# Expert stage: gelu buffers widened from two to four, scratch layout enlarged, and the tail of each ACT and DVE turn reordered

A Trainium2 kernel in raw Bass, reviewed for correctness before it was run.

## The reference

~~~python
import math
import jax, jax.numpy as jnp
from jax import lax
import numpy as np
D_MODEL = 1024
BATCH = 1
SEQ = 512
DEPTH = 2
DEC_BATCH = 8
DEC_SEQ = 4
PAST_LEN = 2048
PAGE_SIZE = 128
N_GLA = (DEPTH + 1) // 2
N_MLA = DEPTH // 2
ALPHA = (2.0 * DEPTH) ** 0.25
BETA = (8.0 * DEPTH) ** -0.25
LN_EPS = 1e-5
RMS_EPS = 1e-6
NEG_INF = -1e30
GLA_HEADS = 4
GLA_DK = D_MODEL // 2 // GLA_HEADS
GLA_DV = D_MODEL // GLA_HEADS
GLA_GATE_RANK = 16
GLA_TAU = 16.0
GLA_CHUNK = 64
GLA_IN = 2 * GLA_HEADS * GLA_DK + 2 * GLA_HEADS * GLA_DV + GLA_GATE_RANK
MLA_HEADS = D_MODEL // 128
MLA_D_NOPE = 128
MLA_D_ROPE = 64
MLA_D_V = 128
MLA_Q_LORA = 3 * D_MODEL // 4
MLA_KV_LORA = D_MODEL // 4
MLA_IN = MLA_Q_LORA + MLA_KV_LORA + MLA_D_ROPE
ROPE_THETA = 10000.0
Q_BLOCK = 128
PEER_HEADS = 8
PEER_N_KEYS = 128
PEER_N_EXPERTS = PEER_N_KEYS ** 2
PEER_TOPK = 16
PEER_D_QUERY = 256
PEER_BLOCK = 128
kernel_name = 'hybrid_gla_mla_peer_step'
def _standardize(x):
    xf = x.astype(jnp.float32)
    mu = jnp.mean(xf, axis=-1, keepdims=True)
    var = jnp.mean(jnp.square(xf - mu), axis=-1, keepdims=True)
    return (xf - mu) * lax.rsqrt(var + LN_EPS)
def layer_norm(x, g, b):
    return (_standardize(x) * g.astype(jnp.float32) + b.astype(jnp.float32)).astype(x.dtype)
def rms_norm(x, g):
    xf = x.astype(jnp.float32)
    y = xf * lax.rsqrt(jnp.mean(jnp.square(xf), axis=-1, keepdims=True) + RMS_EPS)
    return (y * g.astype(jnp.float32)).astype(x.dtype)
def rope_angles(pos):
    half = MLA_D_ROPE // 2
    inv_freq = ROPE_THETA ** (-jnp.arange(half, dtype=jnp.float32) / half)
    return pos.astype(jnp.float32)[:, None] * inv_freq[None, :]
def apply_rope(x, ang):
    half = x.shape[-1] // 2
    xf = x.astype(jnp.float32)
    x1, x2 = xf[..., :half], xf[..., half:]
    c, s = jnp.cos(ang), jnp.sin(ang)
    return jnp.concatenate([x1 * c - x2 * s, x1 * s + x2 * c], axis=-1).astype(x.dtype)
def gla_recurrence(q, k, v, g, s0):
    B, T, H, DK = q.shape
    DV = v.shape[-1]
    C = math.gcd(T, GLA_CHUNK)
    N = T // C
    f32 = jnp.float32
    q, k, v, g = (a.astype(f32).reshape(B, N, C, H, a.shape[-1]) for a in (q, k, v, g))
    b = jnp.cumsum(g, axis=2)
    b_last = b[:, :, -1]
    qd = q * jnp.exp(b)
    kd = k * jnp.exp(-b)
    ke = k * jnp.exp(b_last[:, :, None] - b)
    causal = jnp.tril(jnp.ones((C, C), dtype=bool))
    att = jnp.where(causal, jnp.einsum('bnthk,bnshk->bnhts', qd, kd), 0.0)
    o_intra = jnp.einsum('bnhts,bnshv->bnthv', att, v)
    d_state = jnp.einsum('bnshk,bnshv->bnhkv', ke, v)
    def step(s, inp):
        log_decay, ds = inp
        return jnp.exp(log_decay)[..., None] * s + ds, s
    s_fin, s_start = lax.scan(step, s0.astype(f32),
                              (jnp.swapaxes(b_last, 0, 1), jnp.swapaxes(d_state, 0, 1)))
    o_inter = jnp.einsum('bnthk,nbhkv->bnthv', qd, s_start)
    return (o_intra + o_inter).reshape(B, T, H, DV), s_fin
def gla_mixer(h, s0, w_in, w_g2, b_g, norm_g, w_o):
    B, T, _ = h.shape
    hk, hv = GLA_HEADS * GLA_DK, GLA_HEADS * GLA_DV
    q, k, v, r, gl = jnp.split(h @ w_in, [hk, 2 * hk, 2 * hk + hv, 2 * hk + 2 * hv], axis=-1)
    log_a = jax.nn.log_sigmoid((gl @ w_g2 + b_g).astype(jnp.float32)) / GLA_TAU
    heads = lambda a: a.reshape(B, T, GLA_HEADS, -1)
    o, s_fin = gla_recurrence(heads(q) * (GLA_DK ** -0.5), heads(k), heads(v), heads(log_a), s0)
    o = (_standardize(o) * norm_g.astype(jnp.float32)).astype(h.dtype).reshape(B, T, hv)
    return (o * jax.nn.silu(r)) @ w_o, s_fin.astype(s0.dtype)
def latent_attention(q_lat, q_rope, k_lat, k_rope, q_pos, k_pos):
    B, T, H, DC = q_lat.shape
    qb = math.gcd(T, Q_BLOCK)
    nb = T // qb
    scale = (MLA_D_NOPE + MLA_D_ROPE) ** -0.5
    def block(args):
        ql, qr, qp = args
        s = (jnp.einsum('bqhc,bkc->bhqk', ql, k_lat).astype(jnp.float32)
             + jnp.einsum('bqhr,bkr->bhqk', qr, k_rope).astype(jnp.float32)) * scale
        s = jnp.where(k_pos[None, :] <= qp[:, None], s, NEG_INF)
        p = jax.nn.softmax(s, axis=-1).astype(k_lat.dtype)
        return jnp.einsum('bhqk,bkc->bqhc', p, k_lat)
    split = lambda a: jnp.swapaxes(a.reshape(B, nb, qb, H, a.shape[-1]), 0, 1)
    out = lax.map(block, (split(q_lat), split(q_rope), q_pos.reshape(nb, qb)))
    return jnp.swapaxes(out, 0, 1).reshape(B, T, H, DC)
def mla_mixer(h, past_ckv, past_kr, w_in, g_q, g_kv, w_uq, w_uk, w_uv, w_o):
    B, T, _ = h.shape
    P = past_ckv.shape[1]
    cq, ckv, kr = jnp.split(h @ w_in, [MLA_Q_LORA, MLA_Q_LORA + MLA_KV_LORA], axis=-1)
    q = (rms_norm(cq, g_q) @ w_uq).reshape(B, T, MLA_HEADS, MLA_D_NOPE + MLA_D_ROPE)
    q_nope, q_rope = q[..., :MLA_D_NOPE], q[..., MLA_D_NOPE:]
    pos = P + jnp.arange(T, dtype=jnp.int32)
    ang = rope_angles(pos)
    q_rope = apply_rope(q_rope, ang[None, :, None, :])
    kr = apply_rope(kr, ang[None])
    ckv = rms_norm(ckv, g_kv)
    q_lat = jnp.einsum('bthn,chn->bthc', q_nope, w_uk)
    keys_c = jnp.concatenate([past_ckv.astype(ckv.dtype), ckv], axis=1)
    keys_r = jnp.concatenate([past_kr.astype(kr.dtype), kr], axis=1)
    o_lat = latent_attention(q_lat, q_rope, keys_c, keys_r, pos,
                             jnp.arange(P + T, dtype=jnp.int32))
    o = jnp.einsum('bthc,chv->bthv', o_lat, w_uv).reshape(B, T, MLA_HEADS * MLA_D_V)
    return o @ w_o, ckv, kr
def peer(h, w_q, sub_k1, sub_k2, emb_u, emb_v):
    B, T, D = h.shape
    n = B * T
    x = h.reshape(n, D)
    q = _standardize((x @ w_q).reshape(n, PEER_HEADS, PEER_D_QUERY))
    half = PEER_D_QUERY // 2
    s1 = jnp.einsum('nhd,kd->nhk', q[..., :half], sub_k1.astype(jnp.float32))
    s2 = jnp.einsum('nhd,kd->nhk', q[..., half:], sub_k2.astype(jnp.float32))
    v1, i1 = lax.top_k(s1, PEER_TOPK)
    v2, i2 = lax.top_k(s2, PEER_TOPK)
    n_cand = PEER_TOPK * PEER_TOPK
    cand_s = (v1[..., :, None] + v2[..., None, :]).reshape(n, PEER_HEADS, n_cand)
    cand_i = (i1[..., :, None] * PEER_N_KEYS + i2[..., None, :]).reshape(n, PEER_HEADS, n_cand)
    top_s, top_j = lax.top_k(cand_s, PEER_TOPK)
    expert = jnp.take_along_axis(cand_i, top_j, axis=-1)
    gate = jax.nn.softmax(top_s, axis=-1).astype(h.dtype)
    blk = math.gcd(n, PEER_BLOCK)
    nb = n // blk
    def block(args):
        xb, eb, gb = args
        act = jax.nn.gelu(jnp.einsum('nd,nhkd->nhk', xb, emb_u[eb]), approximate=False) * gb
        return jnp.einsum('nhk,nhkd->nd', act, emb_v[eb])
    out = lax.map(block, (x.reshape(nb, blk, D),
                          expert.reshape(nb, blk, PEER_HEADS, PEER_TOPK),
                          gate.reshape(nb, blk, PEER_HEADS, PEER_TOPK)))
    return out.reshape(B, T, D)
def trunk(x, c, gla_init, mla_past, p):
    new_gla, new_ckv, new_kr = [], [], []
    cond = jax.nn.silu(c)
    for l in range(DEPTH):
        j = l // 2
        mod = (cond @ p['ada_w'][l] + p['ada_b'][l])[:, None, :]
        shift1, scale1, gate1, shift2, scale2, gate2 = jnp.split(mod, 6, axis=-1)
        hm = x * (1 + scale1) + shift1
        if l % 2 == 0:
            out, s_fin = gla_mixer(hm, gla_init[j], p['gla_w_in'][j], p['gla_w_g2'][j],
                                   p['gla_b_g'][j], p['gla_norm_g'][j], p['gla_w_o'][j])
            new_gla.append(s_fin)
        else:
            out, ckv, kr = mla_mixer(hm, mla_past[j][0], mla_past[j][1], p['mla_w_in'][j],
                                     p['mla_g_q'][j], p['mla_g_kv'][j], p['mla_w_uq'][j],
                                     p['mla_w_uk'][j], p['mla_w_uv'][j], p['mla_w_o'][j])
            new_ckv.append(ckv)
            new_kr.append(kr)
        x = layer_norm(ALPHA * x + gate1 * out, p['ln_g'][l, 0], p['ln_b'][l, 0])
        hf = x * (1 + scale2) + shift2
        ffn = peer(hf, p['peer_w_q'][l], p['peer_k1'][l], p['peer_k2'][l],
                   p['peer_u'][l], p['peer_v'][l])
        x = layer_norm(ALPHA * x + gate2 * ffn, p['ln_g'][l, 1], p['ln_b'][l, 1])
    return x, jnp.stack(new_gla), jnp.stack(new_ckv), jnp.stack(new_kr)
def setup_inputs(seed: int = 0) -> dict:
    key = jax.random.key(seed)
    ks = jax.random.split(key, 29)
    def nrm(k, shape, scale=1.0):
        return jax.random.normal(k, shape, jnp.float32) * scale
    n_pages = PAST_LEN // PAGE_SIZE
    n_pool = (DEC_BATCH * n_pages * 5) // 4
    hk, hv = GLA_HEADS * GLA_DK, GLA_HEADS * GLA_DV
    v_cols = jnp.ones((GLA_IN,), jnp.float32).at[2 * hk:2 * hk + hv].set(BETA)
    page_table = jax.random.permutation(ks[7], n_pool)[:DEC_BATCH * n_pages]
    page_table = page_table.reshape(DEC_BATCH, n_pages).astype(jnp.int32)
    d = D_MODEL
    return {
        'x_prompt': nrm(ks[0], (BATCH, SEQ, d)),
        'x_sample': nrm(ks[1], (DEC_BATCH, DEC_SEQ, d)),
        'c_prompt': nrm(ks[2], (BATCH, d)),
        'c_sample': nrm(ks[3], (DEC_BATCH, d)),
        'cache_ckv': nrm(ks[4], (N_MLA, n_pool, PAGE_SIZE, MLA_KV_LORA)),
        'cache_krope': nrm(ks[5], (N_MLA, n_pool, PAGE_SIZE, MLA_D_ROPE)),
        'state_gla': nrm(ks[6], (N_GLA, DEC_BATCH, GLA_HEADS, GLA_DK, GLA_DV), 0.5),
        'page_table': page_table,
        'ada_w': nrm(ks[8], (DEPTH, d, 6 * d), d ** -0.5),
        'ada_b': nrm(ks[9], (DEPTH, 6 * d), 0.02),
        'ln_g': 1.0 + nrm(ks[10], (DEPTH, 2, d), 0.02),
        'ln_b': nrm(ks[11], (DEPTH, 2, d), 0.02),
        'gla_w_in': nrm(ks[12], (N_GLA, d, GLA_IN), d ** -0.5) * v_cols,
        'gla_w_g2': nrm(ks[13], (N_GLA, GLA_GATE_RANK, hk), GLA_GATE_RANK ** -0.5),
        'gla_b_g': nrm(ks[14], (N_GLA, hk), 0.1),
        'gla_norm_g': 1.0 + nrm(ks[15], (N_GLA, GLA_DV), 0.02),
        'gla_w_o': nrm(ks[16], (N_GLA, hv, d), BETA * hv ** -0.5),
        'mla_w_in': nrm(ks[17], (N_MLA, d, MLA_IN), d ** -0.5),
        'mla_g_q': 1.0 + nrm(ks[18], (N_MLA, MLA_Q_LORA), 0.02),
        'mla_g_kv': 1.0 + nrm(ks[19], (N_MLA, MLA_KV_LORA), 0.02),
        'mla_w_uq': nrm(ks[20], (N_MLA, MLA_Q_LORA, MLA_HEADS * (MLA_D_NOPE + MLA_D_ROPE)), MLA_Q_LORA ** -0.5),
        'mla_w_uk': nrm(ks[21], (N_MLA, MLA_KV_LORA, MLA_HEADS, MLA_D_NOPE), MLA_KV_LORA ** -0.5),
        'mla_w_uv': nrm(ks[22], (N_MLA, MLA_KV_LORA, MLA_HEADS, MLA_D_V), BETA * MLA_KV_LORA ** -0.5),
        'mla_w_o': nrm(ks[23], (N_MLA, MLA_HEADS * MLA_D_V, d), BETA * (MLA_HEADS * MLA_D_V) ** -0.5),
        'peer_w_q': nrm(ks[24], (DEPTH, d, PEER_HEADS * PEER_D_QUERY), d ** -0.5),
        'peer_k1': nrm(ks[25], (DEPTH, PEER_N_KEYS, PEER_D_QUERY // 2), (PEER_D_QUERY // 2) ** -0.5),
        'peer_k2': nrm(ks[26], (DEPTH, PEER_N_KEYS, PEER_D_QUERY // 2), (PEER_D_QUERY // 2) ** -0.5),
        'peer_u': nrm(ks[27], (DEPTH, PEER_N_EXPERTS, d), d ** -0.5),
        'peer_v': nrm(ks[28], (DEPTH, PEER_N_EXPERTS, d), BETA),
    }
def reference(x_prompt, x_sample, c_prompt, c_sample, cache_ckv, cache_krope, state_gla,
              page_table, ada_w, ada_b, ln_g, ln_b, gla_w_in, gla_w_g2, gla_b_g, gla_norm_g,
              gla_w_o, mla_w_in, mla_g_q, mla_g_kv, mla_w_uq, mla_w_uk, mla_w_uv, mla_w_o,
              peer_w_q, peer_k1, peer_k2, peer_u, peer_v):
    p = dict(ada_w=ada_w, ada_b=ada_b, ln_g=ln_g, ln_b=ln_b, gla_w_in=gla_w_in,
             gla_w_g2=gla_w_g2, gla_b_g=gla_b_g, gla_norm_g=gla_norm_g, gla_w_o=gla_w_o,
             mla_w_in=mla_w_in, mla_g_q=mla_g_q, mla_g_kv=mla_g_kv, mla_w_uq=mla_w_uq,
             mla_w_uk=mla_w_uk, mla_w_uv=mla_w_uv, mla_w_o=mla_w_o, peer_w_q=peer_w_q,
             peer_k1=peer_k1, peer_k2=peer_k2, peer_u=peer_u, peer_v=peer_v)
    dt = x_prompt.dtype
    bp = x_prompt.shape[0]
    gla_zero = [jnp.zeros((bp, GLA_HEADS, GLA_DK, GLA_DV), dt) for _ in range(N_GLA)]
    no_past = [(jnp.zeros((bp, 0, MLA_KV_LORA), dt), jnp.zeros((bp, 0, MLA_D_ROPE), dt))
               for _ in range(N_MLA)]
    y_prompt, gla_prompt, ckv_prompt, krope_prompt = trunk(x_prompt, c_prompt, gla_zero, no_past, p)
    bs, n_pages = page_table.shape
    past = [(cache_ckv[j][page_table].reshape(bs, n_pages * PAGE_SIZE, MLA_KV_LORA),
             cache_krope[j][page_table].reshape(bs, n_pages * PAGE_SIZE, MLA_D_ROPE))
            for j in range(N_MLA)]
    gla_past = [state_gla[j] for j in range(N_GLA)]
    y_sample, gla_sample, ckv_sample, krope_sample = trunk(x_sample, c_sample, gla_past, past, p)
    return (y_prompt, y_sample, gla_prompt, gla_sample, ckv_prompt, krope_prompt, ckv_sample, krope_sample)
_drawn_inputs = setup_inputs
def setup_inputs(seed=0):
    import zlib
    import numpy as np
    out = dict(_drawn_inputs(seed))
    spreads = {}
    factors = {'cache_ckv': 5.674,
     'cache_krope': 8.0,
     'gla_norm_g': 3.27,
     'mla_g_q': 8.0,
     'mla_g_kv': 2.827,
     'mla_w_uq': 2.813,
     'mla_w_uk': 3.135}
    for name, (base, spread) in spreads.items():
        noise = np.random.default_rng([zlib.crc32(name.encode()), seed]).standard_normal(out[name].shape)
        drawn = base * np.exp(spread * noise) if base else spread * noise
        out[name] = __import__('jax').numpy.asarray(drawn.astype(out[name].dtype))
    for name, factor in factors.items():
        out[name] = (out[name] * factor).astype(out[name].dtype)
    return out
~~~

## The kernel before

This version passed the check below.

Parts that the change does not touch are left out, as marked.

~~~python
import numpy as np
import concourse.bass as bass
from concourse import mybir
from contextlib import ExitStack
F32 = mybir.dt.float32
F32R = mybir.dt.float32r
I32 = mybir.dt.int32
U32 = mybir.dt.uint32
ALU = mybir.AluOpType
ACT = mybir.ActivationFunctionType
AX = mybir.AxisListType.X
P = 128
D = 1024
KC = D // P
SEQ, DEC_B, DEC_T, PAST, PAGE = 512, 8, 4, 2048, 128
NS_TOK = DEC_B * DEC_T
N = SEQ + NS_TOK
HALF = N // 2
TILES = [(i, P) for i in range(SEQ // P)] + [(SEQ // P, NS_TOK)]
NT = len(TILES)
NSEQ = 1 + DEC_B
ALPHA = 4.0 ** 0.25
LN_EPS, RMS_EPS, NEG = 1e-5, 1e-6, -1e30
GH, GDK, GDV, GCH, GTAU = 4, 128, 256, 64, 16.0
NCHUNK = SEQ // GCH
MH, QLORA, KVL, DR, DN = 8, 768, 256, 64, 128
QC = QLORA // P
MSCALE = float(DN + DR) ** -0.5
PH, NK, TOPK = 8, 128, 16
TROWS, TCOLS = 4, 4
TCAND = TROWS * TOPK + (TOPK - TROWS) * TCOLS
RING = 8
SLOT = 1024
TPG = 4
NBLK = N // 32
OHB = 8
NPAGE = PAST // PAGE
PICK = 3
ND = PICK * P
ROWS = TPG + 1
SPREAD = P // NS_TOK
DBLK = ND // 32
STREAM = 32
HEAD_TURNS, CLOSE_TURNS, IN_BUFS, OUT_BUFS = 70, 20, 2, 3
VEC_TURNS = HEAD_TURNS + CLOSE_TURNS
PE_TURNS = NK - VEC_TURNS
# ... lines 47 to 98 left out
class Ring:
# ... lines 100 to 102 left out
    def load(self, sp, src):
# ... lines 104 to 107 left out
        self.loaded = n + 1
    def load_loop(self, sp, srcs, first, count):
        base = self.loaded
        assert base >= RING or first >= 1
        with sp.Fori(first, count) as i:
            for j in range(RING):
                n = base + j
                sp.wait_ge(self.used, (i - first) * RING + (n - RING + 1))
                sp.dma_start(self.buf[:, n % RING, :], srcs(i, j)).then_inc(self.landed[n % RING], 16)
        self.loaded = base + (count - first) * RING
    def take(self, pe):
        n = self.taken
# ... lines 120 to 122 left out
class Arena:
    def __init__(self, buf, width):
        self.buf, self.width, self.at = buf, width, 0
    def __call__(self, *shape, at=None):
        n = int(np.prod(shape))
        if at is not None:
            self.at = at
        a = self.buf[:, self.at:self.at + n]
# ... lines 131 to 141 left out
def build(nc, d):
    ctx = ExitStack()
    with ctx:
        sb = lambda name, w, dt=F32: ctx.enter_context(nc.sbuf_tensor(name, [P, w], dt))
        sem = lambda name: ctx.enter_context(nc.semaphore(name))
        shared = {}
        turns_taken = sem("turns_taken")
        def alone(e):
            e.sem_inc(turns_taken, 1)
        def mark(name, per_use):
            handle, base = shared.get(name, (None, 0))
            handle = handle or sem(name)
            shared[name] = (handle, base + per_use)
            return Mark(handle, base)
        ring_buf = sb("ring", RING * SLOT)[:, :].rearrange("p (s c) -> p s c", c=SLOT)
        x = sb("x", NT * D)[:, :].rearrange("p (t c) -> p t c", c=D)
        hT_buf = sb("hT", KC * N)
        hT = hT_buf[:, :].rearrange("p (k n) -> p k n", n=N)
        modT = sb("modT", 2 * 4 * KC * NSEQ)[:, :].rearrange("p (l w k s) -> p l w k s", l=2, w=4, s=NSEQ)
        lay, ncon = const_layout()
        con = sb("con", ncon)
        arena_w, pick_exp_w = 34360, 10300
        with ExitStack() as over:
            over.enter_context(nc.sbuf_tensor("scratch_head_d", [P, pick_exp_w], F32))
            r_sb = lambda name, *shape: over.enter_context(nc.sbuf_tensor(name, [P, *shape], F32R))
            hD, aD = r_sb("h_parts_d", 2, KC, ND)[:], r_sb("a_parts_d", 2, TPG, ND)[:]
            uD, vD = r_sb("u_parts_d", 2, 2, D)[:], r_sb("v_parts_d", TPG, 2, D)[:]
        arena_buf = sb("arena", arena_w)
        ps = ctx.enter_context(nc.psum_tensor("ps", [P, 8, 512], F32))
        picks = NK // TPG * ROWS
        top = arena_w - 3 * picks
        pick_u, pick_v = (arena_buf[:, top + w * picks:top + (w + 1) * picks].bitcast(I32) for w in (0, 1))
        pick_gate = arena_buf[:, arena_w - picks:arena_w]
        x_kept = nc.dram_tensor("x_kept", (N, D), F32, kind="Internal").ap()
        x_moved = lambda l, back: 16 * NT * (3 + 2 * l + back)
        u_rows = nc.dram_tensor("u_rows", (NK * NK, D), F32, kind="Internal").ap()
        v_rows = d["peer_v"].rearrange("l a (b c) -> (l a b) c", c=D)
        K = {name: con[:, a:a + n] for name, (a, n) in lay.items()}
        ident = K["ident"]
        ring = Ring(ring_buf, [sem(f"slot{i}_landed") for i in range(RING)], sem("slots_used"))
        used = ring.used
        con_in, x_in, stage_over = sem("con_in"), sem("x_in"), sem("stage_over")
        dve_chain = Steps(nc.vector, sem("dve_step"))
# ... lines 185 to 192 left out
        class RowProduct:
# ... lines 194 to 210 left out
            def group(self, pe, src, bank_of, before):
                for t in range(NT):
                    before(t)
                    self.tile(pe, t, src, bank_of(t))
# ... lines 215 to 219 left out
        class RowsOfU:
# ... lines 221 to 233 left out
            def buffers(self, b):
                if b < HEAD_TURNS and self.l == 0:
                    flat = x.rearrange("p t c -> p (t c)")
                    at = 0
# ... lines 238 to 258 left out
            def step(self, e, b):
                if b >= IN_BUFS:
                    self.read(e, b - IN_BUFS)
                e.dma_start(self.buffers(b)[0], d["peer_uT"][self.l, b]).then_inc(self.landed[b % IN_BUFS].sem, 16)
                if b >= 2 and b - 2 not in self.flushed:
                    self.store(e, b - 2)
            def steps(self, e, a, b):
# ... lines 266 to 289 left out
            def copy_on_act(self, e, n, h):
# ... lines 291 to 294 left out
                o = self.buffers(n)[1].rearrange("p (a k r) -> p k a r", a=4, k=KC)[:, 4 * h:4 * h + 4]
                e.activation(o, ps[:, 3 + h, :].rearrange("p (k a r) -> p k a r", k=4, a=4), ACT.Copy).then_inc(self.copied.sem, 1)
        def pair(b):
            return ps[:, b:b + 2, 0:HALF]
        def halves(a):
            return a.rearrange("p (h n) -> p h n", h=2)
        def stage_ada():
            A = Arena(arena_buf, arena_w)
            G6 = 12
            rows, bias = A(G6 * D), A(G6 * D)
            cT = A(KC, NSEQ)
            condT = A(KC, NSEQ)
# ... lines 307 to 318 left out
            def pool(e):
                e.dma_start(bias[0:NSEQ], d["ada_b"].broadcast_to([NSEQ, G6 * D])).then_inc(bias_in, 16)
                e.wait_ge(row_done, G6 + 2)
                e.dma_start(d["mod"], rows[0:NSEQ]).then_inc(rows_saved, 16)
                e.wait_ge(rows_saved, 32)
            def act(e):
                e.wait_ge(c_in, 16)
                e.activation(condT, cT, ACT.Silu).then_inc(cond_ready, 1)
            def pe(e):
# ... lines 328 to 341 left out
                for l in range(2):
                    for w, q in enumerate((0, 1, 3, 4)):
                        for k in range(KC):
                            o = (w * KC + k) * NSEQ
                            src = (l * 6 + q) * D + k * P
                            mm = transpose(e, ps[:, 4 + l, o:o + NSEQ], rows[0:NSEQ, src:src + P])
                    mm.then_inc(colT_ps, 1)
            def dve(e):
                e.wait_ge(bias_in, 16)
                e.sem_inc(row_done, 2)
                with e.Fori(0, G6 // 2) as i:
                    for u in range(2):
                        e.wait_ge(used, i * 16 + 8 * (u + 1))
                        o = bass.ds((i * 2 + u) * D, D)
                        e.tensor_tensor(rows[0:NSEQ, o], ps[0:NSEQ, 2 * u:2 * u + 2, :].rearrange("p a b -> p (a b)"),
                                        bias[0:NSEQ, o], ALU.add).then_inc(row_done, 1)
                for l in range(2):
# ... lines 359 to 364 left out
        def stage_modulate(l, which):
            A = Arena(arena_buf, arena_w)
# ... lines 367 to 396 left out
        def stage_close(l, which, w_o=None, yT=None, turner=None):
            A = Arena(arena_buf, arena_w)
            if yT is not None:
                y_sample = A(D, at=KC * ND)
            gate = A(2, D)
# ... lines 402 to 456 left out
            def dve(e):
                D_ = dve_chain
# ... lines 459 to 509 left out
        def stage_gla(turner):
            A = Arena(arena_buf, arena_w)
# ... lines 512 to 699 left out
            def act(e):
                S_ = Steps(e, sem("gla_act_step"))
# ... lines 702 to 726 left out
                for g in range(4):
                    for t, np_ in TILES:
                        vr.wait(e, g, t)
                        o = (vtok if g < 2 else rtok)[0:np_, t, (g % 2) * 512:(g % 2 + 1) * 512]
                        e.activation(o, ps[0:np_, bank_vr(g, t), :], ACT.Copy if g < 2 else ACT.Silu).then_inc(vr_done, 1)
                for t, np_ in TILES:
                    e.wait_ge(ovar, t + 1)
                    e.activation(rstd[0:np_], rstd[0:np_], ACT.Sqrt).then_inc(ostd, 1)
                    e.wait_ge(oT_ps, t + 1)
                    v = ps[:, 0:2, :].rearrange("p b (k n) -> p (b k) n", k=4)
                    e.activation(hT[:, :, cols(t, np_)], v[:, :, 0:np_], ACT.Copy).then_inc(oT_done, 1)
            def dve(e):
                S_ = dve_chain
# ... lines 740 to 746 left out
                def gate_out(t, np_):
                    e.wait_ge(lsp_done, t + 1)
                    e.scalar_tensor_tensor(out=gtok[0:np_, t], in0=ps[0:np_, gate_bank(t), :], scalar=0.0, in1=tmpA[0:np_],
                                           op0=ALU.min, op1=ALU.subtract).then_inc(g_done, 1)
                def sums_out(t, np_):
                    e.wait_ge(B_ps, t + 1)
# ... lines 753 to 879 left out
        def stage_search(l, turner):
            A = Arena(arena_buf, arena_w)
# ... lines 882 to 897 left out
            ITEMS = [(g, t) for g in range(4) for t in range(4)] + [(3, 4)]
            NI = len(ITEMS)
            last = NI - 1
            QBANKS, SAMPLE_BANK = 2, 2
            bank_of = lambda n: n % QBANKS if n < last else SAMPLE_BANK
            UNITS = [(t, t * P, PH) for t in range(4)] + [(4, 4 * P, PH // SPREAD)]
# ... lines 904 to 934 left out
            def pe(e):
                def queries(n):
# ... lines 937 to 941 left out
                    q_rows.tile(e, t, hT, bank_of(n))
                    if t == 3:
                        q_rows.tile(e, 4, hT, SAMPLE_BANK, NS_TOK * g)
# ... lines 945 to 971 left out
            def act(e):
# ... lines 973 to 985 left out
                for n in range(NI):
                    deviation(n)
                    standardise(n)
                    e.wait_ge(*qT_ps(n + 1))
                    e.activation(qT[:, n % 2], ps[:, 5, :], ACT.Copy).then_inc(qT_done.sem, 1)
                    e.wait_ge(*sc_ps(n + 1))
                    if n >= 2:
                        e.wait_ge(*s1_used(n - 1))
                    e.activation(s1[:, n % 2], ps[:, 6 + n % 2, :], ACT.Copy).then_inc(sc_done.sem, 1)
                    for b in turns_of(n):
                        for h in range(2):
# ... lines 997 to 1001 left out
            def dve(e):
                S_ = dve_chain
# ... lines 1004 to 1029 left out
                def sums(n):
                    Vv = V[:, n % 2].rearrange("p (h w) k -> p h w k", w=2)
                    cv = cand[:, :, 0:TROWS * TOPK].rearrange("p h (a b) -> p h a b", b=TOPK)
                    cw = cand[:, :, TROWS * TOPK:].rearrange("p h (a b) -> p h a b", b=TCOLS)
                    for o, rows, width in ((cv, slice(0, TROWS), TOPK), (cw, slice(TROWS, TOPK), TCOLS)):
                        sh = [P, 2, rows.stop - rows.start, width]
                        ins = e.tensor_tensor(o, Vv[:, :, 0, rows].unsqueeze(3).broadcast_to(sh),
                                              Vv[:, :, 1, 0:width].unsqueeze(2).broadcast_to(sh), ALU.add)
                    return ins
# ... lines 1039 to 1042 left out
                def decode(n):
# ... lines 1044 to 1051 left out
                    e.tensor_copy(step1[:, :, 0:1], Iv[:, :, 0, 0:1])
                    e.tensor_tensor(step1[:, :, 1:], Iv[:, :, 0, 1:], Iv[:, :, 0, 0:TOPK - 1], ALU.subtract)
                    S_.need(made)
                    made = S_.post(e.tensor_tensor(mask, Ju, mask, ALU.bitwise_and))
                    ev = eq[:, v].rearrange("p w (h a b) -> p w h a b", h=2, a=TOPK)
                    sh = [P, TOPK, TOPK]
                    rows = lambda h: e.tensor_tensor(ev[:, 0, h], place[:, h].unsqueeze(2).broadcast_to(sh),
                                                     K["row_start"].unsqueeze(1).broadcast_to(sh), ALU.is_ge)
                    rows(0)
                    S_.need(made)
                    made = S_.post(e.tensor_copy(col, mask))
                    rows(1)
                    S_.need(made)
                    for h in range(2):
# ... lines 1066 to 1079 left out
                for n in range(last + 2):
# ... lines 1081 to 1085 left out
                    for step in range(4):
# ... lines 1087 to 1090 left out
                        if sums_of:
# ... lines 1092 to 1094 left out
                            su_ = S_.post(rank_sums(n - 1, step))
                        if ahead and step < 2:
                            va = variance(n + 1, step + 1, va)
                        if ahead and step == 2:
                            coefficients(n + 1)
                    if keys:
# ... lines 1101 to 1110 left out
                for t, at, heads in UNITS:
                    v = heads_of(G, at, heads)
                    e.tensor_tensor(heads_of(gd, at, heads), v, v[:, :, 0:1].broadcast_to([P, heads, TOPK]), ALU.subtract).then_inc(diff_done.sem, 1)
                for t, at, heads in UNITS:
                    v, total = heads_of(gd, at, heads), gs[:, t, 0:heads]
# ... lines 1116 to 1129 left out
                e.wait_ge(*slot_ps(1))
                e.tensor_copy(slotT[:, :, 0:ND], ps[:, 0:3, 0:ND]).then_inc(slot_done.sem, 2)
            return sp, pe, act, dve, pool
        def top16(e, step, n, src, rest, val, idx):
# ... lines 1134 to 1144 left out
        def stage_gates(l):
            A = Arena(arena_buf, arena_w)
            slotT = A(3, N)
            NBLK = DBLK
# ... lines 1149 to 1207 left out
            def act(e):
# ... lines 1209 to 1211 left out
                def body(i, u):
                    e.wait_ge(*stored[u](i * 16 + 16))
                    def gating(q):
                        e.wait_ge(*oh2_done(i * 16 + (8 * u + q + 1)))
                        for k in range(4):
                            c = 4 * q + k
                            ins = e.activation(oh2[:, q % OHB, k], oh2[:, q % OHB, k], ACT.Copy, scale=cur[:, u, 2, c:c + 1])
                        ins.then_inc(gated_done.sem, 1)
                    gating(2)
                    for q in range(8):
                        if q in (0, 2):
                            gating(q + 4)
                        g = i * 16 + (8 * u + q)
                        e.wait_ge(*oh_read(g + 1 + OHB))
                        o = gb[:, u].rearrange("p (i n) -> p n i", n=32)[:, 4 * q:4 * q + 4]
                        e.activation(o, ps[:, q, :].rearrange("p (n i) -> p n i", n=4), ACT.Copy).then_inc(g_out.sem, 1)
                    e.wait_ge(*g_out(i * 16 + (8 * u + 16)))
                    e.dma_start(d["G"][bass.ds(i * 2 + u, 1)].rearrange("b p c -> (b p) c"), gb[:, u]).then_inc(stored[u].sem, 16)
                over_blocks(e, body)
                for u in range(2):
                    e.wait_ge(*stored[u](16 * (1 + (NBLK + 1 - u) // 2)))
            here = len(stages)
            def sp(e):
                e.wait_ge(stage_over, 4 * here)
                for i, np_ in TILES:
                    e.dma_start(x_kept[i * P:i * P + np_], x[0:np_, i]).then_inc(x_in, 16)
            return sp, pe, act, dve, pool
        def stage_experts(l, turner):
            A = Arena(arena_buf, pick_exp_w)
            Y = A(KC, ND)
            gel = Y[:, 0:2]
            y_sample = A(D)
            gt = [x.rearrange("p t c -> p (t c)")[:, v * DBLK * P:(v + 1) * DBLK * P].rearrange("p (b n) -> p b n", n=P) for v in range(2)]
            assert 2 * DBLK * P <= 3 * D
            xrow = A(2, D)
            v_rows_buf = A(TPG, D)
            spread = v_rows_buf[:, 0].rearrange("p (k n) -> p k n", k=KC)
            dots, coef = A(ROWS), A(ROWS)
            flat = hT_buf[:, :]
            u_got = [flat[:, j * D:(j + 1) * D] for j in range(TPG)] + [x[:, 3]]
            v_got = [v_rows_buf[:, j] for j in range(TPG)] + [x[:, 4]]
            hR, aR, uR, vR = hD, aD, uD, vD
            ACC, KEPT = 6, 2
            acc = ps[:, ACC:ACC + 2, :].rearrange("p b n -> p (b n)")
            turns = NK // TPG
            base = reserve(turns * RING)
            n_slots = TPG * turns
            g_in = [mark(f"G_stored{v}", 16 * turns // 2) for v in range(2)]
            h_ps, h_read, a_hi_done, a_done, y_ps, y_read = (mark(*s) for s in (
                ("H_ps", n_slots), ("H_read", n_slots + 2), ("A_hi", n_slots), ("A_done", n_slots + 2),
                ("Y_ps", KC * turns + 1), ("Y_read", (KC - KEPT) * turns + 2)))
            u_hi, v_hi, u_lo, v_lo, g_mul = (mark(s, n_slots) for s in ("W_hi", "ket_ps__v_hi", "ket_done__u_lo", "att_ps__v_lo", "G_multiplied"))
# ... lines 1264 to 1267 left out
            def sp(e):
                def turn(i, first=False):
                    for j in range(RING):
                        n, tt = base + j, j % TPG
                        if first:
                            e.wait_ge(used, n - RING + 1)
                        else:
# ... lines 1275 to 1277 left out
                        e.dma_start(ring_buf[:, n % RING, :], src).then_inc(ring.landed[n % RING], 16)
                turn(0, first=True)
                with e.Fori(1, turns) as i:
                    turn(i)
# ... lines 1282 to 1290 left out
            def pe(e):
                def hidden(t, tt):
                    hi, lo = uR[:, tt % 2, 0], uR[:, tt % 2, 1]
                    e.wait_ge(*u_lo(t * TPG + (tt + 1)))
                    e.wait_ge(*h_read(t * TPG + (tt + 1)))
                    for k in range(KC):
                        m = slice(k * P, (k + 1) * P)
                        for n, (w, v) in enumerate(((hi, 0), (hi, 1), (lo, 0))):
                            mm = e.matmul(ps[:, tt % 2, 0:ND], w[:, m], hR[:, v, k], start=(k == 0 and n == 0), stop=(k == KC - 1 and n == 2))
                    mm.then_inc(h_ps.sem, 1)
                def output(t):
                    e.wait_ge(*v_lo(t * TPG + TPG))
                    e.wait_ge(*a_done(t * TPG + (TPG + 2)))
                    whole = isinstance(t, int)
                    for m in range(KC):
                        if m >= KEPT:
                            e.wait_ge(*y_read(t * (KC - KEPT) + (m - KEPT + 1)))
                        rows = slice(m * P, (m + 1) * P)
                        for tt in range(TPG):
                            hi, lo = vR[:, tt, 0], vR[:, tt, 1]
                            for n, (w, v) in enumerate(((hi, 0), (hi, 1), (lo, 0))):
                                begins, ends = tt == 0 and n == 0, tt == TPG - 1 and n == 2
                                if m < KEPT:
                                    mm = e.matmul(ps[:, 2 + m, 0:ND], w[:, rows], aR[:, v, tt],
                                                  start=(begins and whole and t == 0), stop=(ends and whole and t == turns - 1))
                                else:
                                    mm = e.matmul(ps[:, 4 + m % 2, 0:ND], w[:, rows], aR[:, v, tt], start=begins, stop=ends)
                        mm.then_inc(y_ps.sem, 1)
                e.sem_inc(y_ps.sem, 1)
# ... lines 1320 to 1330 left out
                def turn(i):
                    hidden(i + 1, 0)
                    hidden(i + 1, 1)
                    output(i)
                    hidden(i + 1, 2)
                    hidden(i + 1, 3)
                turn(0)
                with e.Fori(1, turns - 1) as i:
                    turn(i)
                output(turns - 1)
                ring.taken += turns * RING
            def act(e):
                def hi_part(t, j):
                    n, tt = base + j, j % TPG
                    e.wait_ge(ring.landed[n % RING], t * 16 + 16 * (n // RING + 1))
                    if j < TPG:
                        e.activation(uR[:, tt % 2, 0], ring_buf[:, n % RING, :], ACT.Copy).then_inc(u_hi.sem, 1)
                    else:
                        e.activation(vR[:, tt, 0], ring_buf[:, n % RING, :], ACT.Copy).then_inc(v_hi.sem, 1)
                def gelu(t, tt):
                    e.wait_ge(*h_ps(t * TPG + (tt + 1)))
                    e.wait_ge(*a_done(t * TPG + (tt + 1)))
                    e.activation(gel[:, tt % 2], ps[:, tt % 2, 0:ND], ACT.Gelu).then_inc(h_read.sem, 1)
                def a_hi(t, tt):
                    e.wait_ge(*g_mul(t * TPG + (tt + 1)))
                    e.activation(aR[:, 0, tt], gel[:, tt % 2], ACT.Copy).then_inc(a_hi_done.sem, 1)
                def gates(t, v):
                    src = d["G"][0:DBLK].rearrange("b p c -> p b c")[:, :, bass.ds(t * (TPG * 32), TPG * 32)]
                    e.dma_start(gt[v], src).then_inc(g_in[v].sem, 16)
                def picked_gelu(c):
                    e.wait_ge(*dot_done(c * ROWS + ROWS))
                    e.activation(dots, dots, ACT.Gelu).then_inc(gelu_done.sem, 1)
                def turn(t, v, first=False, last=False, load=True):
                    e.wait_ge(*h_ps(t * TPG + 1))
                    hi_part(t, 2)
                    gelu(t, 0)
                    e.wait_ge(*h_ps(t * TPG + 2))
                    hi_part(t, 3)
                    gelu(t, 1)
                    e.wait_ge(*y_ps(t * KC + 1))
                    for j in range(TPG, RING):
                        hi_part(t, j)
                    if not last:
                        e.wait_ge(*h_ps(t * TPG + 3))
                        hi_part(t + 1, 0)
                    a_hi(t, 0)
                    a_hi(t, 1)
                    gelu(t, 2)
                    a_hi(t, 2)
                    if not first:
                        picked_gelu(t - 1)
                    if not last:
                        e.wait_ge(*h_ps(t * TPG + 4))
                        hi_part(t + 1, 1)
                    gelu(t, 3)
                    a_hi(t, 3)
                    if load:
                        gates(t + 2, v)
                e.sem_inc(h_read.sem, 2)
                e.wait_ge(x_in, x_moved(l, 0))
                gates(0, 0)
                gates(1, 1)
                o = spread.rearrange("p k (g n) -> p k g n", g=SPREAD)
                e.activation(o, hT[:, :, SEQ:N].unsqueeze(2).broadcast_to([P, KC, SPREAD, NS_TOK]), ACT.Copy).then_inc(h_split.sem, 1)
                e.activation(hR[:, 0], hT[:, :, 0:ND], ACT.Copy).then_inc(h_split.sem, 1)
                hi_part(0, 0)
                hi_part(0, 1)
                turn(0, 0, first=True)
                with e.Fori(0, turns // 2 - 2) as i:
                    for u in (1, 2):
                        turn(i * 2 + u, u % 2)
                turn(turns - 3, 1)
                turn(turns - 2, 0, load=False)
                turn(turns - 1, 1, last=True, load=False)
                picked_gelu(turns - 1)
            def pool(e):
                def fetch(rows, at, to, here, s):
                    e.indirect_dma_start(to, None, rows, bass.IndirectOffsetOnAxis(at[:, s:s + 1].bitcast(U32), 0)).then_inc(here.sem, 16)
                def u_fetch(c, j):
                    if c:
# ... lines 1411 to 1419 left out
                e.wait_ge(x_in, x_moved(l, 0))
                for t in range(turns):
                    for j in range(TPG):
                        if t:
                            v_fetch(t - 1, j)
                    for j in range(TPG):
                        u_fetch(t, j)
                    if t:
                        v_fetch(t - 1, TPG)
                    u_fetch(t, TPG)
                for j in range(ROWS):
                    v_fetch(turns - 1, j)
            def dve(e):
                def u_part(t, tt):
                    e.wait_ge(*u_hi(t * TPG + (tt + 1)))
                    e.tensor_tensor(uR[:, tt % 2, 1], ring_buf[:, (base + tt) % RING, :], uR[:, tt % 2, 0].bitcast(F32), ALU.subtract).then_inc(u_lo.sem, 1)
                def v_part(t, tt):
                    e.wait_ge(*v_hi(t * TPG + (tt + 1)))
                    e.tensor_tensor(vR[:, tt, 1], ring_buf[:, (base + TPG + tt) % RING, :], vR[:, tt, 0].bitcast(F32), ALU.subtract).then_inc(v_lo.sem, 1)
                def multiply(t, tt, v):
                    e.wait_ge(*h_read(t * TPG + (tt + 3)))
                    g = gel[:, tt % 2].rearrange("p (b n) -> p b n", n=32)
                    e.tensor_tensor(g, g, gt[v][:, :, tt * 32:(tt + 1) * 32], ALU.mult).then_inc(g_mul.sem, 1)
                def a_lo(t, tt):
                    e.wait_ge(*a_hi_done(t * TPG + (tt + 1)))
                    e.tensor_tensor(aR[:, 1, tt], gel[:, tt % 2], aR[:, 0, tt].bitcast(F32), ALU.subtract).then_inc(a_done.sem, 1)
                def dot(c, j):
                    e.wait_ge(*u_here[j](c * 16 + 16))
                    if j == 0 and not (isinstance(c, int) and c == 0):
                        e.wait_ge(*coef_ready(c))
                    row = u_got[j]
                    e.scalar_tensor_tensor(out=row, in0=row, scalar=1.0, in1=xrow[:, j // TPG], op0=ALU.mult, op1=ALU.mult,
                                           accum_out=dots[:, j:j + 1]).then_inc(dot_done.sem, 1)
                def coefficients(c):
                    e.wait_ge(*gelu_done(c + 1))
                    g = pick_gate[:, c * ROWS:(c + 1) * ROWS] if isinstance(c, int) else pick_gate[:, bass.ds(c * ROWS, ROWS)]
                    e.tensor_tensor(coef, dots, g, ALU.mult).then_inc(coef_ready.sem, 1)
                def accumulate(c, j):
                    e.wait_ge(*v_here[j](c * 16 + 16))
                    if j == 0:
                        e.wait_ge(*coef_ready(c + 1))
                    if not (isinstance(c, int) and c == 0 and j == 0):
                        e.wait_ge(*acc_done(c * ROWS + j))
                    o = acc if j < TPG else y_sample
                    e.scalar_tensor_tensor(out=o, in0=v_got[j], scalar=coef[:, j:j + 1], in1=o, op0=ALU.mult, op1=ALU.add
                                           ).then_inc(acc_done.sem, 1)
                def add_y(t, first=False):
                    if not first:
                        coefficients(t - 1)
                    for m in range(KC):
                        if m >= KEPT:
                            e.wait_ge(*y_ps(t * KC + (m + 2)))
                            e.tensor_tensor(Y[:, m], Y[:, m], ps[:, 4 + m % 2, 0:ND], ALU.add).then_inc(y_read.sem, 1)
                        if m < TPG:
                            if not first:
                                accumulate(t - 1, m)
                        else:
                            dot(t, m - TPG)
                def first_half(t, pair_of, v):
                    u_part(t, 2)
                    e.wait_ge(*g_in[v](pair_of * 16 + 16))
                    multiply(t, 0, v)
                    u_part(t, 3)
                    multiply(t, 1, v)
                def second_half(t, v, last=False, rows=True):
                    for tt in range(TPG - 1):
                        v_part(t, tt)
                    if not last:
                        u_part(t + 1, 0)
                    v_part(t, TPG - 1)
                    a_lo(t, 0)
                    a_lo(t, 1)
                    if rows:
                        if not (isinstance(t, int) and t == 1):
                            accumulate(t - 2, TPG)
                        dot(t - 1, TPG)
                    multiply(t, 2, v)
                    a_lo(t, 2)
                    if not last:
                        u_part(t + 1, 1)
                    multiply(t, 3, v)
                    a_lo(t, 3)
                e.sem_inc(y_read.sem, 2)
                e.sem_inc(a_done.sem, 2)
                e.wait_ge(*h_split(2))
                e.tensor_tensor(hR[:, 1], hT[:, :, 0:ND], hR[:, 0].bitcast(F32), ALU.subtract).then_inc(h_split.sem, 1)
                u_part(0, 0)
                u_part(0, 1)
                for v in range(2):
                    e.wait_ge(*xrow_ps(v + 1))
                    b = 4 + 2 * v
                    e.tensor_copy(xrow[:, v].rearrange("p (a k r) -> p k a r", a=4, k=KC),
                                  ps[:, b:b + 2, :].rearrange("p b (k a r) -> p (b k) a r", a=4, r=STREAM)).then_inc(xrow_done.sem, 1)
                e.wait_ge(*xrow_done(2))
                e.memset(Y[:, KEPT:].rearrange("p k n -> p (k n)"), 0.0).then_inc(zeroed.sem, 1)
                e.memset(acc, 0.0).then_inc(zeroed.sem, 1)
                e.memset(y_sample, 0.0).then_inc(zeroed.sem, 1)
                e.wait_ge(*zeroed(3))
                first_half(0, 0, 0)
                second_half(0, 0, rows=False)
                first_half(1, 0, 1)
                add_y(0, first=True)
                second_half(1, 1)
                with e.Fori(0, turns // 2 - 2) as i:
# ... lines 1524 to 1533 left out
                add_y(turns - 1)
                accumulate(turns - 2, TPG)
                dot(turns - 1, TPG)
                for m in range(KEPT):
                    e.tensor_copy(Y[:, m], ps[:, 2 + m, 0:ND])
                coefficients(turns - 1)
                for j in range(ROWS):
                    accumulate(turns - 1, j)
                e.sem_inc(used, turns * RING)
            return sp, pe, act, dve, pool
        def stage_latent(turner):
            A = Arena(arena_buf, arena_w)
# ... lines 1546 to 1588 left out
            def pe(e):
                for g in range(2):
                    def bank_free(t):
                        if g and t >= 3:
                            e.wait_ge(raw_done, t - 2)
                    lat_rows.group(e, hT, lambda t: (5 * g + t) % 8, bank_free)
# ... lines 1595 to 1610 left out
            def act(e):
# ... lines 1612 to 1626 left out
                for t, np_ in TILES:
                    e.wait_ge(cT_ps, t + 1)
                    v = ps[:, 5:7, :].rearrange("p b (k n) -> p (b k) n", k=4)
                    e.activation(cqT[:, :, cols(t, np_)], v[:, 0:QC, 0:np_], ACT.Copy)
                    e.activation(ckvT[:, :, cols(t, np_)], v[:, QC:QC + 2, 0:np_], ACT.Copy)
                    e.activation(krT[0:DR, cols(t, np_)], ps[0:DR, 7, 0:np_], ACT.Copy).then_inc(cT_done, 1)
            def dve(e):
                S_ = dve_chain
# ... lines 1635 to 1688 left out
            def pe2(e):
# ... lines 1690 to 1703 left out
                def latent_out(n):
                    i = n % 4
                    if i == 0 and n:
                        values(n // 4 - 1)
                    e.wait_ge(pT_done, n + 1)
# ... lines 1709 to 1760 left out
            def act2(e):
                for h in range(MH):
                    e.wait_ge(used, hslot(h) + 1)
                    if h:
                        e.wait_ge(ql_ps, 2 * h)
                    e.activation(halves(qn), pair(5), ACT.Copy).then_inc(qn_done, 1)
                    for c in range(2):
                        e.wait_ge(ql_ps, 2 * h + c + 1)
                        if h >= 2 and c == 0:
                            e.wait_ge(sc_ps, 4 * (h - 1))
                        e.activation(halves(qlat[:, h % 2, c]), pair(5), ACT.Copy).then_inc(ql_done, 1)
                    for i in range(4):
                        n = 4 * h + i
# ... lines 1774 to 1781 left out
            def copy_pT(e, m):
                w = (m % 4 + 1) * P
                e.wait_ge(pT_ps, m + 1)
                e.activation(pT[:, m % 2, 0:w], ps[:, 2, 0:w], ACT.Copy).then_inc(pT_done, 1)
            def dve2(e):
                S_ = dve_chain
# ... lines 1788 to 1849 left out
            B = Arena(arena_buf, arena_w)
# ... lines 1851 to 1942 left out
            def dve3(e):
                S_ = sem("sample_step")
# ... lines 1945 to 2052 left out
def kernel(x_prompt, x_sample, c_prompt, c_sample, cache_ckv, cache_krope, state_gla, page_table, ada_w, ada_b,
# ... lines 2054 to 2059 left out
    cat = np.concatenate
    def rows(w):
        return w.reshape(4, 2, P, -1, 512).transpose(3, 0, 2, 1, 4).reshape(-1, P, SLOT)
    def blocks(w):
# ... lines 2064 to 2100 left out
    for name, v in ins.items():
        v = np.ascontiguousarray(v)
        arrays["in_" + name] = v
        d[name] = nc.dram_tensor("in_" + name, v.shape, mybir.dt.from_np(v.dtype), kind="ExternalInput").ap()
    for name, shape in outs.items():
        d[name] = nc.dram_tensor(name, shape, F32, kind="ExternalOutput").ap()
    d["mod"] = nc.dram_tensor("mod_rows", (NSEQ, 12 * D), F32, kind="Internal").ap()
    d["G"] = nc.dram_tensor("gates_dense", (NBLK, P, NK * 32), F32, kind="Internal").ap()
# ... lines 2109 to 2123 left out
~~~

## The change

The dense expert stage gives each of the four key tiles of a turn its own gelu buffer, where tiles two apart used to share one. `gelu(t, tt)` then waits only for the same tile of the previous turn, so ACT can run the gelus of tiles 2 and 3 before copying tile 2's high part. DVE likewise multiplies tiles 2 and 3 before it takes their low parts, with the picked-row work filling the gaps. The stage's scratch width grows to 11100 columns to hold the two added buffers.

~~~diff
--- before.py
+++ after.py
@@ -159,9 +159,9 @@
         hT = hT_buf[:, :].rearrange("p (k n) -> p k n", n=N)
         modT = sb("modT", 2 * 4 * KC * NSEQ)[:, :].rearrange("p (l w k s) -> p l w k s", l=2, w=4, s=NSEQ)
         lay, ncon = const_layout()
         con = sb("con", ncon)
-        arena_w, pick_exp_w = 34360, 10300
+        arena_w, pick_exp_w = 34360, 11100
         with ExitStack() as over:
             over.enter_context(nc.sbuf_tensor("scratch_head_d", [P, pick_exp_w], F32))
             r_sb = lambda name, *shape: over.enter_context(nc.sbuf_tensor(name, [P, *shape], F32R))
             hD, aD = r_sb("h_parts_d", 2, KC, ND)[:], r_sb("a_parts_d", 2, TPG, ND)[:]
@@ -1238,9 +1238,9 @@
             return sp, pe, act, dve, pool
         def stage_experts(l, turner):
             A = Arena(arena_buf, pick_exp_w)
             Y = A(KC, ND)
-            gel = Y[:, 0:2]
+            gel = [Y[:, 0], Y[:, 1], A(ND), A(ND)]
             y_sample = A(D)
             gt = [x.rearrange("p t c -> p (t c)")[:, v * DBLK * P:(v + 1) * DBLK * P].rearrange("p (b n) -> p b n", n=P) for v in range(2)]
             assert 2 * DBLK * P <= 3 * D
             xrow = A(2, D)
@@ -1348,13 +1348,14 @@
                     else:
                         e.activation(vR[:, tt, 0], ring_buf[:, n % RING, :], ACT.Copy).then_inc(v_hi.sem, 1)
                 def gelu(t, tt):
                     e.wait_ge(*h_ps(t * TPG + (tt + 1)))
-                    e.wait_ge(*a_done(t * TPG + (tt + 1)))
-                    e.activation(gel[:, tt % 2], ps[:, tt % 2, 0:ND], ACT.Gelu).then_inc(h_read.sem, 1)
+                    if not (isinstance(t, int) and t == 0):
+                        e.wait_ge(*a_done(t * TPG + (tt - 1)))
+                    e.activation(gel[tt], ps[:, tt % 2, 0:ND], ACT.Gelu).then_inc(h_read.sem, 1)
                 def a_hi(t, tt):
                     e.wait_ge(*g_mul(t * TPG + (tt + 1)))
-                    e.activation(aR[:, 0, tt], gel[:, tt % 2], ACT.Copy).then_inc(a_hi_done.sem, 1)
+                    e.activation(aR[:, 0, tt], gel[tt], ACT.Copy).then_inc(a_hi_done.sem, 1)
                 def gates(t, v):
                     src = d["G"][0:DBLK].rearrange("b p c -> p b c")[:, :, bass.ds(t * (TPG * 32), TPG * 32)]
                     e.dma_start(gt[v], src).then_inc(g_in[v].sem, 16)
                 def picked_gelu(c):
@@ -1375,15 +1376,15 @@
                         hi_part(t + 1, 0)
                     a_hi(t, 0)
                     a_hi(t, 1)
                     gelu(t, 2)
-                    a_hi(t, 2)
-                    if not first:
-                        picked_gelu(t - 1)
                     if not last:
                         e.wait_ge(*h_ps(t * TPG + 4))
                         hi_part(t + 1, 1)
                     gelu(t, 3)
+                    a_hi(t, 2)
+                    if not first:
+                        picked_gelu(t - 1)
                     a_hi(t, 3)
                     if load:
                         gates(t + 2, v)
                 e.sem_inc(h_read.sem, 2)
@@ -1437,13 +1438,13 @@
                     e.wait_ge(*v_hi(t * TPG + (tt + 1)))
                     e.tensor_tensor(vR[:, tt, 1], ring_buf[:, (base + TPG + tt) % RING, :], vR[:, tt, 0].bitcast(F32), ALU.subtract).then_inc(v_lo.sem, 1)
                 def multiply(t, tt, v):
                     e.wait_ge(*h_read(t * TPG + (tt + 3)))
-                    g = gel[:, tt % 2].rearrange("p (b n) -> p b n", n=32)
+                    g = gel[tt].rearrange("p (b n) -> p b n", n=32)
                     e.tensor_tensor(g, g, gt[v][:, :, tt * 32:(tt + 1) * 32], ALU.mult).then_inc(g_mul.sem, 1)
                 def a_lo(t, tt):
                     e.wait_ge(*a_hi_done(t * TPG + (tt + 1)))
-                    e.tensor_tensor(aR[:, 1, tt], gel[:, tt % 2], aR[:, 0, tt].bitcast(F32), ALU.subtract).then_inc(a_done.sem, 1)
+                    e.tensor_tensor(aR[:, 1, tt], gel[tt], aR[:, 0, tt].bitcast(F32), ALU.subtract).then_inc(a_done.sem, 1)
                 def dot(c, j):
                     e.wait_ge(*u_here[j](c * 16 + 16))
                     if j == 0 and not (isinstance(c, int) and c == 0):
                         e.wait_ge(*coef_ready(c))
@@ -1488,17 +1489,17 @@
                         u_part(t + 1, 0)
                     v_part(t, TPG - 1)
                     a_lo(t, 0)
                     a_lo(t, 1)
-                    if rows:
-                        if not (isinstance(t, int) and t == 1):
-                            accumulate(t - 2, TPG)
-                        dot(t - 1, TPG)
                     multiply(t, 2, v)
-                    a_lo(t, 2)
+                    if rows and not (isinstance(t, int) and t == 1):
+                        accumulate(t - 2, TPG)
                     if not last:
                         u_part(t + 1, 1)
                     multiply(t, 3, v)
+                    a_lo(t, 2)
+                    if rows:
+                        dot(t - 1, TPG)
                     a_lo(t, 3)
                 e.sem_inc(y_read.sem, 2)
                 e.sem_inc(a_done.sem, 2)
                 e.wait_ge(*h_split(2))
~~~

## The check

The check is the build for the chip, then a run in the instruction-level simulator with its race detector on. The run must end, and the outputs must be finite and agree with the reference within bounds. The ways it can end:

A. it passes
B. a data race: two accesses to the same memory (SBUF, PSUM or DRAM) that nothing orders, a PSUM bank conflict among them
C. a semaphore race: a wait that different increments can meet, or an increment or clear that is not ordered with a wait and can change what the wait sees
D. deadlock or hang: instructions wait on each other for ever, whether the build finds the cycle, the simulator stops, or the run times out
E. NaN or inf turns up in an output or on the way
F. wrong values: finite, but they differ from the reference by more than the check allows
G. a read of memory that was never written or still holds another tile's data, or an access out of bounds
H. the build refuses the kernel: no space, an operand or instruction that the hardware rules do not allow, or a check of the builder such as low-precision accumulation
I. the chip stops the program with an error

## The review, before the run

**Gelu buffers and `a_done`.** ACT writes `gel[tt]` and DVE multiplies it in place. ACT then reads it in `a_hi`, and DVE reads it last in `a_lo`. DVE starts `a_done` at 2, so `a_lo` number n leaves it at n+3. The previous user of `gel[tt]` is n = 4(t-1)+tt, which gives 4t+tt-1. That is exactly `a_done(t * TPG + (tt - 1))`.
- Turn 0 has no earlier user within the stage, so skipping the wait is sound. `gelu(0, 0)` also needs `h_ps`, which needs `u_lo` from DVE in this stage.
- In the loop the smallest wait is 3 above the base (t=1, tt=0).

**The rest of the chain.** `multiply` waits for `h_read` n+3, with 2 preset, so it follows gelu n. `a_hi` waits for `g_mul` n+1 and `a_lo` waits for `a_hi_done` n+1. Safe.

**`aR`.** `a_hi(t, *)` still follows `y_ps(t * KC + 1)`, so `output(t-1)` has finished reading. `a_lo(t-1, tt)` is covered by the wait in `gelu(t, tt)`. Safe.

**PSUM banks 0 and 1.** `hidden` waits for `h_read(n+1)`, meaning gelu n-2 has emptied that bank. Unchanged and safe.

**`uR`.** `hi_part(t+1, 1)` still sits behind `h_ps(4t+4)`, so `hidden(t, 3)` is done with that half. Safe.

**Deadlock in the new order.**
- ACT runs gelu 2, `hi_part(t+1, 1)`, gelu 3, `a_hi` 2, `picked_gelu`, `a_hi` 3.
- DVE runs multiply 2, `accumulate(t-2, 4)`, `u_part(t+1, 1)`, multiply 3, `a_lo` 2, `dot(t-1, 4)`, `a_lo` 3.
- Each wait points to something earlier on the other engine. `picked_gelu(t-1)` needs the dot, which stands behind `a_lo` 2 on DVE, and `a_hi` 2 precedes `picked_gelu`.
- The relative order of accumulate and dot for row 4 is kept, so the visible Pool fetch order still matches. No cycle found.

**Gate tiles.** `gates(t + 2, v)` is issued after `a_hi(t, 3)`, hence after all four multiplies of turn t. Safe.

**Space.** The stage now takes 3072 + 768 + 1024 + 2048 + 4096 + 10 = 11018 columns, within 11100. The float32r tensors add 6144 + 3072 + 4096 + 8192 = 21504, ending near 32604. The picks start at 34360 - 480 = 33880. It fits.

**Layout shared with the next stage (least trust).** `Y` and `y_sample` are results that `stage_close` picks up by address from the same arena. The consumer says `y_sample = A(D, at=KC * ND)`, which is columns 3072 to 4095.
- Before the change, `gel` was a view of `Y` and took no space, so `y_sample = A(D)` landed at 3072. The two agreed.
- Now `gel = [Y[:, 0], Y[:, 1], A(ND), A(ND)]` allocates 768 columns between `Y` and `y_sample`. The producer's `y_sample` moves to 3840 to 4863.
- The diff does not touch `stage_close`. Its 1024 columns therefore hold `gel[2]`, then `gel[3]`, then only the first 256 columns of the true sums, at the wrong place.
- Its `gate = A(2, D)` starts at 4096 and covers the other 768 true columns.

DVE zeroes and accumulates into the new address, and nothing shown copies the result back to 3072. The sample tokens' expert output is therefore replaced by the last turn's gated gelu values plus a shifted quarter of the real result.

This happens in both layers. It reaches `y_sample` directly. Through layer 0 it also reaches `ckv_sample` and `krope_sample`. The feed-forward term is a sizeable part of the normalised sum, so rounding bounds cannot absorb it.

**Why not another symptom.** All the misread columns were written with finite values, so no uninitialised read or NaN is expected. The stage hand-off uses `stage_over`, and the old `gate` also lay over live expert buffers (`xrow`). The version before passed the check with that overlap. Part of that hand-off code is hidden, which leaves some chance of a race on the moved accumulator.

Chances: A 4%, B 5%, C 1%, D 2%, E 1%, F 84%, G 1%, H 2%, I 0%.

Forecast: F

## The result

The version gave wrong values.

~~~text
output 0 (1, 512, 1024): relative error 6.938e-04 (under 2e-2 is asked for); farthest at (0, 381, 530): -1.095839500427246 for -1.1738899946212769
output 1 (8, 4, 1024): relative error 4.289e-01 (under 2e-2 is asked for); farthest at (5, 2, 88): -1.5956394672393799 for 2.552518606185913
output 2 (1, 1, 4, 128, 256): relative error 2.247e-06 (under 2e-2 is asked for); farthest at (0, 0, 0, 72, 121): 123.66344451904297 for 123.66398620605469
output 3 (1, 8, 4, 128, 256): relative error 1.120e-06 (under 2e-2 is asked for); farthest at (0, 0, 3, 119, 134): -6.130712985992432 for -6.130757808685303
output 4 (1, 1, 512, 256): relative error 2.325e-06 (under 2e-2 is asked for); farthest at (0, 0, 485, 33): -3.3564887046813965 for -3.35656476020813
output 5 (1, 1, 512, 64): relative error 3.986e-06 (under 2e-2 is asked for); farthest at (0, 0, 444, 1): 1.1413973569869995 for 1.1413034200668335
output 6 (1, 8, 4, 256): relative error 1.397e-01 (under 2e-2 is asked for); farthest at (0, 2, 2, 14): 3.9064218997955322 for 2.177025318145752
output 7 (1, 8, 4, 64): relative error 1.377e-01 (under 2e-2 is asked for); farthest at (0, 7, 3, 13): -0.3814535439014435 for 0.26497000455856323
~~~

## The repair

A later version passed the same check. Against the failing version:

~~~diff
--- before.py
+++ after.py
@@ -1233,20 +1233,20 @@
             here = len(stages)
             def sp(e):
                 e.wait_ge(stage_over, 4 * here)
                 for i, np_ in TILES:
                     e.dma_start(x_kept[i * P:i * P + np_], x[0:np_, i]).then_inc(x_in, 16)
             return sp, pe, act, dve, pool
         def stage_experts(l, turner):
             A = Arena(arena_buf, pick_exp_w)
             Y = A(KC, ND)
+            y_sample = A(D)
             gel = [Y[:, 0], Y[:, 1], A(ND), A(ND)]
-            y_sample = A(D)
             gt = [x.rearrange("p t c -> p (t c)")[:, v * DBLK * P:(v + 1) * DBLK * P].rearrange("p (b n) -> p b n", n=P) for v in range(2)]
             assert 2 * DBLK * P <= 3 * D
             xrow = A(2, D)
             v_rows_buf = A(TPG, D)
             spread = v_rows_buf[:, 0].rearrange("p (k n) -> p k n", k=KC)
             dots, coef = A(ROWS), A(ROWS)
             flat = hT_buf[:, :]
             u_got = [flat[:, j * D:(j + 1) * D] for j in range(TPG)] + [x[:, 3]]
             v_got = [v_rows_buf[:, j] for j in range(TPG)] + [x[:, 4]]
~~~

## Why

The fault is the order of two allocations in `stage_experts`. `Arena` is a bump allocator: each call takes the next columns, unless `at` resets the position. `Y = A(KC, ND)` takes 8 × 384 = 3072 columns.

Before the change, `gel = Y[:, 0:2]` was a view and took no columns. `y_sample = A(D)` therefore lay at 3072 to 4095. `stage_close` finds the same data by a fixed address: `y_sample = A(D, at=KC * ND)`, again 3072 to 4095.

The change wrote `gel = [Y[:, 0], Y[:, 1], A(ND), A(ND)]` above `y_sample = A(D)`. The two new buffers take 2 × 384 = 768 columns, so the producer's `y_sample` moved to 3840 to 4863. The consumer's line was not changed. Its 1024 columns then hold three things:
- 3072 to 3455 is `gel[2]` and 3456 to 3839 is `gel[3]`, left from the last turn.
- 3840 to 4095 is the first 256 columns of the true sums, seen as columns 768 to 1023.
- The other 768 true columns, 4096 to 4863, lie under the consumer's `gate = A(2, D)`.

In the code shown, DVE writes the sample tokens' sums only to the moved tile: `o = acc if j < TPG else y_sample`. Everything the consumer reads is finite, so no NaN appears, and the race detector reported nothing.

The pattern of errors fits. Output 1, the sample tokens' result, is off by 4.289e-01. Outputs 6 and 7 are off by 1.397e-01 and 1.377e-01, because they are layer 1's sample latents and follow layer 0's experts. Output 3, the sample GLA state, comes before any expert stage and is right to 1.120e-06. Outputs 0, 2, 4 and 5 belong to the prompt, whose expert sums go through `Y` and through `acc` in PSUM; neither moved, and all four are within bounds.

The repair moves `y_sample = A(D)` up, directly after `Y`. It is again at 3072, and the two gelu buffers take 4096 to 4863. `xrow` and everything after it keep the columns they had in the failing version, so the total stays 11018 of 11100. This cures the fault: producer and consumer name the same bytes again. It consists of this one move, so no line of it is unrelated.

The wider scratch, the new wait `a_done(t * TPG + (tt - 1))` and the reordered ACT and DVE turns all stay in the repaired version, which passes. None of them causes the error.

The body of `stage_close` that reads `y_sample` is left out above, so how the wrong columns enter the sum is not seen. The run also does not separate the error that layer 1's expert stage adds to output 1 from what layer 0 passes on.

## On a chip

The harm would be the same on a chip: the producer writes at column 3840 and the consumer reads at 3072, whatever the timing, so the same three sample outputs come out wrong, and nothing in the code shown raises an error. This rests on the code; the kernel was not run on a chip.

## The review in hindsight

The forecast was right, and for the cause that the repair confirms. The deciding step was to look outside the changed stage for whoever reads the buffers by address: "The consumer says `y_sample = A(D, at=KC * ND)`, which is columns 3072 to 4095." Set beside the 768 new columns, this gave the move to 3840 and the split of what `stage_close` would read.

The review also predicted which outputs would fail: `y_sample` directly, and `ckv_sample` and `krope_sample` through layer 0. The tool shows exactly these three. It closed the new semaphore arithmetic with counts and the reordered turns by following the order on both engines, and the repaired version keeps both and passes. It kept 5% for a race because part of the hand-off was hidden; the run reported none.

## What to carry to other kernels

When a view becomes an allocation in a bump-allocated layout, every later buffer moves, up to the next one placed at a fixed offset. For each moved buffer, look for another stage that finds it by a fixed offset such as `at=KC * ND`, and compare the two addresses in numbers. Checking that the total still fits does not find this. The race detector did not find it either, since a wrong address is not a missing order, and no NaN appeared, because the misread columns were written and finite. Put buffers that outlive a stage before that stage's private scratch.
